# A change to a kernel

A Trainium2 kernel in Tile. Each change is traced through the code before it is run; then its result is given, and at the end why.

## The inputs

From the reference program:

~~~python
D_MODEL = 1024
BATCH = 1
SEQ = 1024
DEPTH = 1
HEAD_DIM = 64
ATTN_WIDTH = D_MODEL // 2
N_ATTN_HEADS = ATTN_WIDTH // HEAD_DIM
N_KV_HEADS = 2
GQA_GROUP = N_ATTN_HEADS // N_KV_HEADS
KV_WIDTH = N_KV_HEADS * HEAD_DIM
N_BRANCH = 3
MLP_WIDTH = D_MODEL - ATTN_WIDTH
MLP_GROUP_DIM = 64
N_MLP_GROUPS = MLP_WIDTH // MLP_GROUP_DIM
MIX_WIDTH = ATTN_WIDTH + MLP_WIDTH
IN_SIZES = (ATTN_WIDTH, KV_WIDTH, KV_WIDTH, KV_WIDTH, KV_WIDTH, KV_WIDTH, KV_WIDTH,
            N_BRANCH * N_ATTN_HEADS, MLP_WIDTH, MLP_WIDTH)
IN_WIDTH = sum(IN_SIZES)
CMP_LEN = 32
CMP_STRIDE = 16
CMP_HIDDEN = 256
SLC_LEN = 64
SLC_TOPK = 16
WINDOW = 512
QBLK = 64
CHUNK = 128
D_FF = -(-8 * D_MODEL // (3 * 256)) * 256
ALPHA = (2.0 * DEPTH) ** 0.25
BETA = (8.0 * DEPTH) ** -0.25
LN_EPS = 1e-5
NEG = -1e30
FORCED_SCORE = 1e6
kernel_name = "hymba_nsa_gmlp_deepnorm_adaln"
_first_inputs = setup_inputs
_narrow_inputs = setup_inputs
~~~

The reference program's inputs, by name, type and shape:

~~~text
x: float32 [1, 1024, 1024]
c: float32 [1, 1024]
w_ada: float32 [1, 1024, 6144]
b_ada: float32 [1, 6144]
w_in: float32 [1, 1024, 2328]
cmp_pos: float32 [1, 2, 32, 64]
cmp_w1: float32 [1, 2, 2048, 256]
cmp_w2: float32 [1, 2, 256, 64]
vn_g: float32 [1, 512]
vn_b: float32 [1, 512]
w_s: float32 [1, 8, 128, 128]
b_s: float32 [1, 8, 128]
out_g: float32 [1, 1024]
w_o: float32 [1, 1024, 1024]
ln1_g: float32 [1, 1024]
ln1_b: float32 [1, 1024]
w1: float32 [1, 1024, 2816]
w3: float32 [1, 1024, 2816]
w2: float32 [1, 2816, 1024]
ln2_g: float32 [1, 1024]
ln2_b: float32 [1, 1024]
~~~

## The kernel

This version passes the check below. Parts that the changes do not touch are left out, as marked.

~~~python
from contextlib import ExitStack
import concourse.bass as bass
import concourse.tile as tile
from concourse import mybir
from concourse.masks import make_identity
from concourse._compat import with_exitstack
F32 = mybir.dt.float32
F32R = mybir.dt.float32r
AF = mybir.ActivationFunctionType
ALU = mybir.AluOpType
AX = mybir.AxisListType.X
PSUM = bass.MemoryType.PSUM
S = 1024
D = 1024
NT = 8
NK = 8
NH = 8
# ... lines 18 to 22 left out
SLOPE = [2.0 ** -(h + 1) for h in range(NH)]
OFF = {"q": 0, "kc": 512, "vc": 640, "ksl": 768, "vsl": 896, "kwn": 1024, "vwn": 1152, "gt": 1280, "u": 1304, "v": 1816}
def f(ap):
    return ap.bitcast(F32)
@with_exitstack
def hymba_kernel(ctx, tc, x, c, w_ada, b_ada, w_in, cmp_pos, cmp_w1, cmp_w2, vn_g, vn_b, w_s, b_s,
# ... lines 29 to 31 left out
    w_ada, w_in, w_o, w1, w3, w2 = w_ada[0], w_in[0], w_o[0], w1[0], w3[0], w2[0]
    dma = nc.sync.dma_start
    def dump(name, ap):
        if dbg is not None and name in dbg:
            dma(dbg[name], ap)
    cst = ctx.enter_context(tc.tile_pool(name="cst", bufs=1))
    blk = ctx.enter_context(tc.tile_pool(name="blk", bufs=1))
# ... lines 39 to 46 stand in the diff
    def load(o, i, la=4):
        d = dma(o, i)
        if len(marks) >= la:
            tc.add_manual_dep(d.ins, marks[-la].name,
                              mybir.DependencyInfo(mybir.DependencyClass.NoSync, mybir.DependencyReason.DATA), reason="pace")
        return d
    def RAW(nm="raw"):
        cnt[0] += 1
        return blk.tile([128, 1024], F32, tag="raw", name=f"{nm}{cnt[0]}", bufs=NR)
    cnt = [0]
    def B(shape=(128, 1024), dt=F32, nm="b"):
        cnt[0] += 1
        return blk.tile(list(shape), dt, tag="b", name=f"{nm}{cnt[0]}", bufs=NB)
    def H2(dt=F32, tag="h2", bufs=4):
        tag, bufs = ("pt", 4) if tag[:2] == "pt" else ("h2", 4)
        cnt[0] += 1
        return sml.tile([128, 512], dt, tag=tag, name=f"{tag}{cnt[0]}", bufs=bufs)
    def G(nm="g"):
        cnt[0] += 1
        return psg.tile([128, 512], F32, tag="g", name=f"{nm}{cnt[0]}", bufs=3)
    def mm3(o, lh, rh, start, stop, mk=True):
        nc.tensor.matmul(o, lh[0], rh[0], start=start, stop=False)
        nc.tensor.matmul(o, lh[0], rh[1], start=False, stop=False)
        r = nc.tensor.matmul(o, lh[1], rh[0], start=False, stop=stop)
        if stop and mk:
            mark(r)
    def rnd(e, o, i):
        if e == "A":
            nc.scalar.activation(o, i, AF.Copy)
        elif e == "P":
            nc.gpsimd.tensor_scalar(o, i, 1.0, 0.0, ALU.mult, ALU.add)
        else:
            nc.vector.tensor_copy(o, i)
    def sub(e, o, i, h):
        (nc.gpsimd if e == "P" else nc.vector).tensor_tensor(o, i, f(h), ALU.subtract)
    ident = cst.tile([128, 128], F32, name="ident")
    make_identity(nc, ident)
    ones = cst.tile([128, 128], F32, name="ones")
    nc.vector.memset(ones, 1.0)
    mhalf = cst.tile([128, 1], F32, name="mhalf")
    nc.vector.memset(mhalf, -0.5)
# ... lines 88 to 112 stand in the diff
    nc.vector.tensor_copy(cols, pc[:, 0:88])
    bcol, l1g, l1b, og, bs = cols[:, 8:56], cols[:, 56:64], cols[:, 64:72], cols[:, 72:80], cols[:, 80:88]
    cact = cst.tile([128, 8], F32, name="cact")
# ... lines 116 to 171 stand in the diff
            raw = RAW()
            for (s0, s1, d0) in j0:
                load(raw[:, :per * n].rearrange("p (k n) -> p k n", n=n)[:, :m, d0:d0 + s1 - s0],
                    src[k0 * 128:(k0 + m) * 128, s0:s1].rearrange("(k p) n -> p k n", p=128))
            h, l = B(dt=F32R, nm="wH"), B(dt=F32R, nm="wL")
            rnd(eh, h[:, :m * n], raw[:, :m * n])
            sub(el, l[:, :m * n], raw[:, :m * n], h[:, :m * n])
            for i in range(m):
                res.append((h[:, i * n:(i + 1) * n], l[:, i * n:(i + 1) * n]))
        return res
    def proj_ts(t, w, n, o):
        sl = slice(t * 128, (t + 1) * 128)
        for k in range(NK):
            mm3(o, (hH[k][:, sl], hL[k][:, sl]), w[k], k == 0, k == NK - 1)
    def proj_ws(w, hf, o):
        cs = slice(hf * 512, hf * 512 + 512)
# ... lines 188 to 193 left out
    dma(vnb, vn_b[0:1].to_broadcast([128, 512]))
    def g64(ap):
        return ap.rearrange("p (g d) -> p g d", d=64)
    def bc64(ap, n):
        return ap.unsqueeze(2).to_broadcast([128, n, 64])
    ws_raw = B(nm="ws")
# ... lines 200 to 224 stand in the diff
        nc.vector.tensor_scalar(st[:, 0:8], st[:, 0:8], 1.0 / 64, None, ALU.mult)
        nc.gpsimd.tensor_tensor(g64(gv), g64(gv), bc64(st[:, 0:8], 8), ALU.subtract)
        sq = H2(tag="sq", bufs=2)
        nc.scalar.activation(sq, gv, AF.Square)
        nc.vector.tensor_reduce(out=st[:, 8:16], in_=g64(sq), op=ALU.add, axis=AX)
        rstd(st[:, 8:16], st[:, 8:16], 8, 1.0 / 64)
# ... lines 231 to 239 stand in the diff
        if t % 2 == 0:
            yb = B(nm="ym")
            ym += [yb[:, 0:512], yb[:, 512:1024]]
            ym_blocks = yb
# ... lines 244 to 263 stand in the diff
        nc.scalar.activation(sq[:, :n * 64], y, AF.Square)
        nc.vector.tensor_reduce(out=st[:, 0:n], in_=g64(sq[:, :n * 64]), op=ALU.add, axis=AX)
        rstd(st[:, 0:n], st[:, 0:n], n, 1.0 / 64)
        e.tensor_tensor(g64(y), g64(y), bc64(st[:, 0:n], n), ALU.mult)
    for t in range(NT):
        st = sml.tile([128, 16], F32, name="st")
# ... lines 270 to 317 stand in the diff
    kcL = cst.tile([128, 2, 64], F32R, name="kcL")
    vcm = [cst.tile([128, 128], F32R, name=f"vcm{i}") for i in range(2)]
    for a in range(2):
        wk = split_w_ws(w_in, OFF["kc" if a == 0 else "vc"])
        kT = B(nm="kT")
        for hf in range(2):
# ... lines 324 to 329 stand in the diff
            nc.vector.memset(bv[:, :, :, 63:64], 0.0)
            for lp in range(2):
                for kv in range(2):
                    src = kT[kv * 64:kv * 64 + 64, :]
                    base = src[:, q * 16 + lp:q * 16 + lp + 1]
                    iv = bass.AP(tensor=base.tensor, offset=base.offset, ap=[list(base.ap[0]), [2, 8], [16, 63]])
                    pv = posT[kv * 64:kv * 64 + 64, a * 32 + q * 16 + lp:a * 32 + q * 16 + lp + 15:2]
# ... lines 337 to 339 left out
        for q in range(2):
# ... lines 341 to 343 left out
            for l4 in range(0, 8, 4):
                raw = RAW()
                r0 = (q * 8 + l4) * 128
                load(raw.rearrange("p (l n) -> p l n", l=4), cmp_w1[0, a, r0:r0 + 512].rearrange("(l p) n -> p l n", p=128))
                cH, cL = B(dt=F32R, nm="cH"), B(dt=F32R, nm="cL")
                rnd("P", cH, raw)
                sub("V", cL, raw, cH)
                for l in range(4):
                    s1 = slice((l4 + l) * 128, (l4 + l + 1) * 128)
# ... lines 353 to 370 stand in the diff
                nc.tensor.matmul(p[:, 0:128], w2d[:, i].rearrange("p a d -> p (a d)"), hT[:, i, :], start=(i == 0), stop=(i == 1))
            kf = kcH.rearrange("p v n -> p (v n)")
            rnd("A", kf, p[:, 0:128])
            sub("V", kcL.rearrange("p v n -> p (v n)"), p[:, 0:128], kf)
        else:
            for i in range(2):
                nc.tensor.matmul(p[:, 0:64], hT[:, i, :], w2a[:, i, :], start=(i == 0), stop=(i == 1))
            for kv in range(2):
                src = p[kv * 64:kv * 64 + 64, 0:64]
                for z in range(2):
                    d = vcm[kv][z * 64:z * 64 + 64]
                    rnd("A", d[:, 0:64], src)
                v0 = vcm[kv][kv * 64:kv * 64 + 64]
                for z in range(2):
                    sub("V", vcm[kv][z * 64:z * 64 + 64, 64:128], src, v0[:, 0:64])
# ... lines 386 to 407 stand in the diff
    gate = cst.tile([128, 8, 24], F32, name="gate")
    for t in range(NT):
        if t % 2 == 0:
            vb = B(dt=F32R, nm="V")
            V += [vb[:, 0:512], vb[:, 512:1024]]
        o = G("pvg")
        proj_ts(t, wvg, 280, o[:, 0:280])
        vv = V[t].rearrange("p (b z d) -> p b z d", b=4, z=2)
        ov = o[:, 0:256].rearrange("p (b d) -> p b d", d=64)
# ... lines 417 to 428 stand in the diff
        for a in range(2):
# ... lines 430 to 439 stand in the diff
            proj_ws(wq, hf, o)
            for a in range(2):
                h = pr + 4 * a
# ... lines 443 to 561 stand in the diff
    lab = B(nm="lab")
    load(lab, ln1_b[0:1].to_broadcast([128, 1024]))
    nc.gpsimd.tensor_scalar(lab, lab, ALPHA, 0.0, ALU.mult, ALU.add)
    def ln(r, z):
        st6 = sml.tile([128, 2, 6], F32, name="st6")
        mv = sml.tile([128, 4], F32, name="mv")
        for a in range(2):
            nc.vector.bn_stats(st6[:, a, :], r[:, a * 512:a * 512 + 512])
        nc.vector.bn_aggr(mv[:, 0:2], st6)
# ... lines 571 to 579 stand in the diff
            for j in range(4):
                nc.tensor.transpose(out=p[:, j * 128:(j + 1) * 128], in_=(ym[t] if a else Y[t])[:, j * 128:(j + 1) * 128],
                                    identity=ident)
            sl = slice(a * 512, a * 512 + 512)
            rnd("A", yH[:, sl], p)
# ... lines 585 to 587 left out
        for hf in range(2):
            o = G("pwo")
            cs = slice(hf * 512, hf * 512 + 512)
            for k in range(NK):
                ks = slice(k * 128, k * 128 + 128)
                mm3(o, (yH[:, ks], yL[:, ks]), (wo[k][0][:, cs], wo[k][1][:, cs]), k == 0, k == NK - 1)
# ... lines 594 to 606 stand in the diff
                    b1, b2 = B(dt=F32R, nm="h2H"), B(dt=F32R, nm="h2L")
                cs = slice((k % 2) * 512, (k % 2) * 512 + 512)
                h2H[hf, k], h2L[hf, k] = b1[:, cs], b2[:, cs]
                p = G("pz")
                for j in range(4):
                    nc.tensor.transpose(out=p[:, j * 128:(j + 1) * 128], in_=Z[hf * 4 + j][:, k * 128:(k + 1) * 128],
                                        identity=ident)
# ... lines 614 to 636 left out
    for g in range(NG):
        r1, r3 = load_up(w1, g), load_up(w3, g)
        acts = []
        for ff in range(2):
            s1 = split_up(r1, ff, "P")
# ... lines 642 to 648 stand in the diff
                    p = G("pf")
                    for k in range(NK):
                        ws = slice(k * 128, k * 128 + 128)
                        mm3(p, (w[0][:, ws], w[1][:, ws]), (h2H[hf, k], h2L[hf, k]), k == 0, k == NK - 1)
                    o.append(p)
                s = H2(tag="hf")
                nc.scalar.activation(s, o[0], AF.Silu)
                nc.vector.tensor_tensor(s, s, o[1], ALU.mult)
                rnd("P", aH[:, cs], s)
                sub("V", aL[:, cs], s, aH[:, cs])
        w2s = []
        for ff in range(2):
# ... lines 661 to 667 stand in the diff
            w2s.append((h, l))
        if g == NG - 1:
            l2g = B(nm="l2g")
            load(l2g, ln2_g[0:1].to_broadcast([128, 1024]))
            l2b = B(nm="l2b")
# ... lines 673 to 690 left out
def kernel(**inputs):
# ... lines 692 to 696 left out
    for name in _INS:
        a = _np.ascontiguousarray(inputs[name])
        arrays[f"in_{name}"] = a
        args.append(nc.dram_tensor(f"in_{name}", a.shape, mybir.dt.from_np(a.dtype), kind="ExternalInput").ap())
# ... lines 701 to 705 left out
~~~

## The check

Each version is built for the chip and then run in the instruction-level simulator with its race detector on. The run must end, and the outputs must be finite and agree with the reference within bounds. A version can fail by a data race, a semaphore race, a deadlock, NaN or inf, wrong values, a read of memory that it has not written, or a refusal by the build. The simulator fills memory that was never written with NaN and refuses most reads of bytes that still belong to an earlier tile. Tile gives a tile its slot at its first write; tiles of one tag take their slots in the order in which the code first writes them, while other ready work may be reordered; a deadlock over slots is found when the kernel is built. The race detector takes semaphore waits and drains, with what follows from them, as order. Queue order serves between TensorE's matmuls and transposes, except in the row-tile case below; on another engine it does not order a compute instruction's write after an earlier compute instruction's read, whatever the distance. It also counts as data races, when nothing orders them, two engines on one PSUM bank and 32-partition quadrant, reads included; two matmuls from different row tiles of one tiling mode into one bank and quadrant; and two Pool instructions in which different Q7 cores both read or both write the same 16 partitions, the cores being counted from each operand's start partition. A wait on an engine's compute instruction covers its earlier compute instructions. Most reads of SBUF or PSUM bytes last written under another tensor's name are refused, padding included.

## Change 1, to the kernel above

~~~diff
--- before.py
+++ after.py
@@ -39,8 +39,8 @@
     sml = ctx.enter_context(tc.tile_pool(name="sml", bufs=2))
     pss = ctx.enter_context(tc.tile_pool(name="pss", bufs=2, space=PSUM))
     psg = ctx.enter_context(tc.tile_pool(name="psg", bufs=4, space=PSUM))
-    NB = 39
-    NR = 5
+    NB = 42
+    NR = 4
     marks = []
     def mark(ins):
         marks.append(ins.ins)
@@ -88,25 +88,18 @@
     def rstd(o, v, n, scale):
         nc.vector.tensor_scalar(o, v, scale, EPS, ALU.mult, ALU.add)
         nc.gpsimd.tensor_tensor(o, o, mhalf.to_broadcast([128, n]), ALU.pow)
-    rows = cst.tile([88, 128], F32, name="rows")
+    rows = B(nm="rows")[0:88, 0:128]
     dma(rows[0:8], c.rearrange("o (k p) -> (o k) p", p=128))
     dma(rows[8:56], b_ada.rearrange("o (k p) -> (o k) p", p=128))
     dma(rows[56:64], ln1_g.rearrange("o (k p) -> (o k) p", p=128))
     dma(rows[64:72], ln1_b.rearrange("o (k p) -> (o k) p", p=128))
     dma(rows[72:80], out_g.rearrange("o (k p) -> (o k) p", p=128))
     dma(rows[80:88], b_s[0])
-    wada = []
-    def load_ada(j0, hf, k):
-        t = RAW("ada")
-        load(t.rearrange("p (a n) -> p a n", a=2),
-            w_ada[k * 128:(k + 1) * 128, j0 * 1024:(j0 + 2) * 1024].rearrange("p (a n) -> p a n", a=2)[:, :, hf * 512:(hf + 1) * 512])
-        return t
     xt = []
-    for t in range(4):
+    def load_x(t):
         xb = B(nm="x")
         dma(xb, x[t * 128:(t + 1) * 128])
         xt.append(xb)
-    ada0 = [load_ada(0, 0, k) for k in range(NK)]
     pc = G("pc")
     nc.tensor.transpose(out=pc[:, 0:88], in_=rows, identity=ident[0:88, 0:88])
     cols = cst.tile([128, 88], F32, name="cols")
@@ -116,56 +109,84 @@
     nc.scalar.activation(cact, cols[:, 0:8], AF.Tanh, scale=0.5)
     nc.vector.scalar_tensor_tensor(cact, cact, 1.0, cols[:, 0:8], ALU.add, ALU.mult)
     nc.vector.tensor_scalar(cact, cact, 0.5, None, ALU.mult)
-    def ada_acc(tiles, acc):
-        for k in range(NK):
-            if k == 0:
-                nc.vector.tensor_scalar(acc, tiles[k], cact[:, 0:1], None, ALU.mult)
-            else:
-                nc.vector.scalar_tensor_tensor(acc, tiles[k], cact[:, k:k + 1], acc, ALU.mult, ALU.add)
     mod = cst.tile([128, 4, 8], F32, name="mod")
-    def ada_cols(acc, hf, m, j0):
-        p = G("pm")
+    def ada_fma(acc, w, k):
+        if k == 0:
+            nc.vector.tensor_scalar(acc, w, cact[:, 0:1], None, ALU.mult)
+        else:
+            nc.vector.scalar_tensor_tensor(acc, w, cact[:, k:k + 1], acc, ALU.mult, ALU.add)
+    def ada_cols(acc, m, j0, c0, n):
         for a in range(2):
-            for kk in range(4):
-                o = a * 4 + kk
-                nc.tensor.matmul(p[:, o:o + 1], acc[:, a * 512 + kk * 128:a * 512 + (kk + 1) * 128], ones[:, 0:1],
-                                 start=True, stop=True)
-        for a in range(2):
+            p = G("pm")
+            for i in range(n):
+                nc.tensor.transpose(out=p[:, i * 128:(i + 1) * 128], in_=acc[:, a, i * 128:(i + 1) * 128], identity=ident)
+            o = mod[:, m + a, c0:c0 + n]
+            nc.vector.tensor_reduce(out=o, in_=p[:, 0:n * 128].rearrange("p (i q) -> p i q", q=128), op=ALU.add, axis=AX)
             j = j0 + a
-            nc.vector.scalar_tensor_tensor(mod[:, m + a, hf * 4:hf * 4 + 4], p[:, a * 4:a * 4 + 4], float(a),
-                                           bcol[:, j * 8 + hf * 4:j * 8 + hf * 4 + 4], ALU.add, ALU.add)
-    acc0 = B(nm="acc")
-    ada_acc(ada0, acc0)
-    ada_cols(acc0, 0, 0, 0)
-    ada1 = [load_ada(0, 1, k) for k in range(NK)]
-    acc1 = B(nm="acc")
-    ada_acc(ada1, acc1)
-    ada_cols(acc1, 1, 0, 0)
-    for t in range(4, 8):
-        xb = B(nm="x")
-        dma(xb, x[t * 128:(t + 1) * 128])
-        xt.append(xb)
+            nc.vector.scalar_tensor_tensor(o, o, float(a), bcol[:, j * 8 + c0:j * 8 + c0 + n], ALU.add, ALU.add)
+    wvH, wvL = [], []
+    def load_wv(k2):
+        raw = RAW()
+        dma(raw.rearrange("p (k n) -> p k n", k=2),
+            w_in[k2 * 256:(k2 + 1) * 256, OFF["v"]:OFF["v"] + 512].rearrange("(k p) n -> p k n", p=128))
+        h, l = B(dt=F32R, nm="wH"), B(dt=F32R, nm="wL")
+        rnd("A", h, raw)
+        sub("V", l, raw, h)
+        for i in range(2):
+            wvH.append(h[:, i * 512:(i + 1) * 512])
+            wvL.append(l[:, i * 512:(i + 1) * 512])
+    adat = {}
+    def load_ada_q(q):
+        for k2 in range(4):
+            t = B(nm="ada")
+            for kk in range(2):
+                r0 = (k2 * 2 + kk) * 128
+                dma(t[:, kk * 512:(kk + 1) * 512].rearrange("p (a n) -> p a n", a=2),
+                    w_ada[r0:r0 + 128, 0:2048].rearrange("p (a n) -> p a n", a=2)[:, :, q * 256:(q + 1) * 256])
+            adat[q, k2] = t
     hH = [B(dt=F32R, nm="hH") for _ in range(NK)]
     hL = [B(dt=F32R, nm="hL") for _ in range(NK)]
-    for hf in range(2):
+    def make_h(k, hf):
         cs = slice(hf * 512, hf * 512 + 512)
+        p = G("pt")
+        for j in range(4):
+            nc.tensor.transpose(out=p[:, j * 128:(j + 1) * 128], in_=xt[hf * 4 + j][:, k * 128:(k + 1) * 128],
+                                identity=ident)
+        t = H2(tag="hf")
+        nc.scalar.activation(t, p, AF.Identity, scale=mod[:, 1, k:k + 1], bias=mod[:, 0, k:k + 1])
+        rnd("P", hH[k][:, cs], t)
+        sub("V", hL[k][:, cs], t, hH[k][:, cs])
+    load_ada_q(0)
+    for t in range(4):
+        load_x(t)
+    load_wv(0)
+    for q in range(1, 4):
+        load_ada_q(q)
+        load_wv(q)
+    for t in range(4, 8):
+        load_x(t)
+    acc4 = [pss.tile([128, 2, 512], F32, tag="s", name=f"pv0_{i}") for i in range(2)]
+    for q in range(4):
+        aq = H2(tag="aq")
         for k in range(NK):
-            p = G("pt")
-            for j in range(4):
-                nc.tensor.transpose(out=p[:, j * 128:(j + 1) * 128], in_=xt[hf * 4 + j][:, k * 128:(k + 1) * 128],
-                                    identity=ident)
-            t = H2(tag="hf")
-            nc.scalar.activation(t, p, AF.Identity, scale=mod[:, 1, k:k + 1], bias=mod[:, 0, k:k + 1])
-            rnd("P", hH[k][:, cs], t)
-            sub("V", hL[k][:, cs], t, hH[k][:, cs])
-    def split_w_ws(src, j0, eh="P", el="V"):
+            ada_fma(aq, adat[q, k // 2][:, (k % 2) * 512:(k % 2) * 512 + 512], k)
+        ada_cols(aq.rearrange("p (a n) -> p a n", a=2), 0, 0, q * 2, 2)
+        for k in (2 * q, 2 * q + 1):
+            make_h(k, 0)
+            for t in range(4):
+                sl = slice(t * 128, (t + 1) * 128)
+                mm3(acc4[t // 2][:, t % 2, :], (hH[k][:, sl], hL[k][:, sl]), (wvH[k], wvL[k]), k == 0, k == NK - 1)
+    for k in range(NK):
+        make_h(k, 1)
+    wv = list(zip(wvH, wvL))
+    def split_w_ws(src, j0, eh="A", el="V"):
         raw = RAW()
         load(raw.rearrange("p (k n) -> p k n", k=NK), src[:, j0:j0 + 128].rearrange("(k p) n -> p k n", p=128))
         h, l = B(dt=F32R, nm="wH"), B(dt=F32R, nm="wL")
         rnd(eh, h, raw)
         sub(el, l, raw, h)
         return h, l
-    def split_w_ts(src, j0, n, per, eh="P", el="V"):
+    def split_w_ts(src, j0, n, per, eh="A", el="V"):
         res = []
         for k0 in range(0, NK, per):
             m = min(per, NK - k0)
@@ -200,25 +221,69 @@
     dma(ws_raw.rearrange("p (g s) -> p g s", g=8), w_s[0].rearrange("g t s -> t g s"))
     nc.gpsimd.affine_select(out=ws_raw.rearrange("p (g s) -> p g s", g=8), in_=ws_raw.rearrange("p (g s) -> p g s", g=8),
                             pattern=[[0, 8], [-1, 128]], compare_op=ALU.is_ge, fill=0.0, base=0, channel_multiplier=1)
-    wsH, wsL = B(dt=F32R, nm="wsH"), B(dt=F32R, nm="wsL")
+    bg = []
+    def bgstep(n=1):
+        for _ in range(n):
+            if bg:
+                bg.pop(0)()
+    def ada_tiles(view, acc):
+        def one(k):
+            t = RAW("ada")
+            load(t.rearrange("p (a n) -> p a n", a=2), view[k * 128:(k + 1) * 128].rearrange("p (a n) -> p a n", a=2)
+                 if len(view.shape) == 2 else view[k * 128:(k + 1) * 128], 3)
+            ada_fma(acc(), t, k)
+        for k in range(NK):
+            bg.append(lambda k=k: one(k))
+    def lazy(nm):
+        c_ = []
+        def get():
+            if not c_:
+                c_.append(B(nm=nm))
+            return c_[0]
+        return get
+    rowt = {}
+    def ada_row(j, nm):
+        acc = lazy("acc")
+        ada_tiles(w_ada[:, j * 1024:(j + 1) * 1024], acc)
+        def fin():
+            br = RAW("br")
+            load(br[0:1], b_ada[0:1, j * 1024:(j + 1) * 1024])
+            nc.vector.tensor_tensor(acc()[0:1], acc()[0:1], br[0:1], ALU.add)
+            o = rowt[nm] = B(nm=nm)
+            for hf in range(2):
+                p = G("pr")
+                nc.tensor.matmul(p, ones, acc()[:, hf * 512:hf * 512 + 512], start=True, stop=True)
+                nc.vector.tensor_scalar(o[:, hf * 512:hf * 512 + 512], p, 1.0, None, ALU.add)
+        bg.append(fin)
+    ada_row(2, "g1r")
+    for hf in range(2):
+        acc_ = lazy("acc")
+        ada_tiles(w_ada[:, 3072:5120].rearrange("p (a n) -> p a n", a=2)[:, :, hf * 512:(hf + 1) * 512], acc_)
+        bg.append(lambda hf=hf, acc_=acc_: ada_cols(acc_().rearrange("p (a n) -> p a n", a=2), 2, 3, hf * 4, 4))
+    A2 = cst.tile([128, 8], F32, name="A2")
+    B2 = cst.tile([128, 8], F32, name="B2")
+    def fin_ab():
+        nc.vector.tensor_tensor(A2, l1g, mod[:, 3, :], ALU.mult)
+        nc.vector.tensor_tensor(B2, l1b, mod[:, 3, :], ALU.mult)
+        nc.vector.tensor_tensor(B2, B2, mod[:, 2, :], ALU.add)
+    bg.append(fin_ab)
+    wsT = B(nm="wsT")
     for a in range(2):
         p = G("pws")
         for g in range(4):
             nc.tensor.transpose(out=p[:, g * 128:(g + 1) * 128], in_=ws_raw[:, (a * 4 + g) * 128:(a * 4 + g + 1) * 128],
                                 identity=ident)
-        sl = slice(a * 512, a * 512 + 512)
-        rnd("A", wsH[:, sl], p)
-        sub("V", wsL[:, sl], p, wsH[:, sl])
-    wv = split_w_ts(w_in, [(OFF["v"], OFF["v"] + 512, 0)], 512, 2)
-    vnH = [[None] * 2 for _ in range(2)]
-    vnL = [[None] * 2 for _ in range(2)]
+        rnd("A", wsT[:, a * 512:a * 512 + 512], p)
+    vn = [None] * 4
     for t in range(NT):
-        a, b = t // 4, t % 4
-        if b % 2 == 0:
-            vnH[a][b // 2], vnL[a][b // 2] = B(dt=F32R, nm="vnH"), B(dt=F32R, nm="vnL")
-        o = G("pv")
-        proj_ts(t, wv, 512, o)
-        gv = H2(tag="gv", bufs=2)
+        if t % 2 == 0:
+            vn[t // 2] = B(nm="vn")
+        gv = vn[t // 2][:, (t % 2) * 512:(t % 2) * 512 + 512]
+        if t < 4:
+            o = acc4[t // 2][:, t % 2, :]
+        else:
+            o = G("pv")
+            proj_ts(t, wv, 512, o)
         nc.scalar.activation(gv, o, AF.Gelu_apprx_tanh)
         st = sml.tile([128, 16], F32, name="st")
         nc.vector.tensor_reduce(out=st[:, 0:8], in_=g64(gv), op=ALU.add, axis=AX)
@@ -231,9 +296,7 @@
         nc.vector.tensor_tensor(g64(gv), g64(gv), bc64(st[:, 8:16], 8), ALU.mult)
         nc.gpsimd.tensor_tensor(gv, gv, vng, ALU.mult)
         nc.gpsimd.tensor_tensor(gv, gv, vnb, ALU.add)
-        sl = slice((b % 2) * 512, (b % 2) * 512 + 512)
-        rnd("A", vnH[a][b // 2][:, sl], gv)
-        sub("V", vnL[a][b // 2][:, sl], gv, vnH[a][b // 2][:, sl])
+        bgstep()
     wu = split_w_ts(w_in, [(OFF["u"], OFF["u"] + 512, 0)], 512, 2)
     ym = []
     for t in range(NT):
@@ -244,20 +307,18 @@
         o = G("pu")
         proj_ts(t, wu, 512, o)
         nc.scalar.activation(ym[t], o, AF.Gelu_apprx_tanh)
+        bgstep()
         if t % 2 == 0:
             continue
-        a, b2 = t // 4, (t % 4) // 2
-        vh, vl = vnH[a][b2], vnL[a][b2]
+        vv = vn[t // 2].rearrange("p (n g d) -> p n g d", n=2, d=64)
         for g in range(0, 8, 4):
-            o = pss.tile([128, 1024], F32, tag="s", name=f"psv{t}_{g}")
+            o = G("psv")
             for gg in range(4):
-                oo = o[:, gg * 256:gg * 256 + 128]
-                ws = slice((g + gg) * 128, (g + gg + 1) * 128)
-                pick = lambda v: v.rearrange("p (n g d) -> p n g d", n=2, d=64)[:, :, g + gg, :]
-                mm3(oo, (wsH[:, ws], wsL[:, ws]), (pick(vh), pick(vl)), True, True, False)
+                nc.tensor.matmul(o[:, gg * 128:(gg + 1) * 128], wsT[:, (g + gg) * 128:(g + gg + 1) * 128], vv[:, :, g + gg, :],
+                                 start=True, stop=True)
             for gg in range(4):
                 yv = ym_blocks.rearrange("p (n g d) -> p n g d", n=2, d=64)[:, :, g + gg, :]
-                nc.vector.scalar_tensor_tensor(yv, o[:, gg * 256:gg * 256 + 128].rearrange("p (n d) -> p n d", d=64),
+                nc.vector.scalar_tensor_tensor(yv, o[:, gg * 128:(gg + 1) * 128].rearrange("p (n d) -> p n d", d=64),
                                                bs[:, g + gg:g + gg + 1], yv, ALU.add, ALU.mult)
     def rms(y, n, st, e):
         sq = H2(tag="sq", bufs=2)
@@ -270,48 +331,14 @@
         rms(ym[t], 8, st, nc.gpsimd)
     for t in range(NT):
         dump(f"ym{t}", ym[t])
-    def ada_sec(j0):
-        accs = []
-        for hf in range(2):
-            acc = B(nm="acc")
-            ada_acc([load_ada(j0, hf, k) for k in range(NK)], acc)
-            accs.append(acc)
-        return accs
-    def load_ada1(j, k):
-        t = RAW("ada")
-        load(t, w_ada[k * 128:(k + 1) * 128, j * 1024:(j + 1) * 1024])
-        return t
-    def ada_row(j, o):
-        acc = B(nm="acc")
-        ada_acc([load_ada1(j, k) for k in range(NK)], acc)
-        br = RAW("br")
-        load(br[0:1], b_ada[0:1, j * 1024:(j + 1) * 1024])
-        nc.vector.tensor_tensor(acc[0:1], acc[0:1], br[0:1], ALU.add)
-        for hf in range(2):
-            p = G("pr")
-            nc.tensor.matmul(p, ones, acc[:, hf * 512:hf * 512 + 512], start=True, stop=True)
-            nc.vector.tensor_scalar(o[:, hf * 512:hf * 512 + 512], p, 1.0, None, ALU.add)
-    g1r = B(nm="g1r")
-    ada_row(2, g1r)
-    a34 = ada_sec(3)
-    for hf in range(2):
-        ada_cols(a34[hf], hf, 2, 3)
-    g2r = B(nm="g2r")
-    ada_row(5, g2r)
-    dump("mod", mod.rearrange("p a b -> p (a b)"))
-    dump("g1r", g1r)
-    A2 = cst.tile([128, 8], F32, name="A2")
-    B2 = cst.tile([128, 8], F32, name="B2")
-    nc.vector.tensor_tensor(A2, l1g, mod[:, 3, :], ALU.mult)
-    nc.vector.tensor_tensor(B2, l1b, mod[:, 3, :], ALU.mult)
-    nc.vector.tensor_tensor(B2, B2, mod[:, 2, :], ALU.add)
-    posr = cst.tile([64, 64], F32, name="posr")
+    posb = B(nm="posb")
+    posr = posb[0:64, 0:64]
     dma(posr, cmp_pos[0].rearrange("a l d -> (a l) d"))
-    posd = cst.tile([64, 2, 64], F32, name="posd")
+    posd = posb[0:64, 64:192].rearrange("p (a d) -> p a d", a=2)
     nc.vector.tensor_copy(posd[:, 0], posr)
     nc.vector.tensor_copy(posd[:, 1], posr)
     p = G("pp")
-    nc.tensor.transpose(out=p[:, 0:64], in_=posd.rearrange("p a d -> p (a d)"), identity=ident[0:64, 0:64])
+    nc.tensor.transpose(out=p[:, 0:64], in_=posb[0:64, 64:192], identity=ident[0:64, 0:64])
     posT = cst.tile([128, 64], F32, name="posT")
     nc.vector.tensor_copy(posT, p[:, 0:64])
     kcH = cst.tile([128, 2, 64], F32R, name="kcH")
@@ -324,6 +351,7 @@
             o = G("pk")
             proj_ws(wk, hf, o)
             rnd("A", kT[:, hf * 512:hf * 512 + 512], o)
+            bgstep()
         bb = [B(nm="blk") for _ in range(2)]
         for q in range(2):
             bv = bb[q].rearrange("p (l v n) -> p l v n", l=8, v=2)
@@ -353,18 +381,19 @@
                     s2 = slice(l * 256, (l + 1) * 256)
                     mm3(hid[:, 0:256], (bH[:, s1], bL[:, s1]), (cH[:, s2], cL[:, s2]),
                         q == 0 and l4 + l == 0, q == 1 and l4 + l == 7)
-        hs = sml.tile([128, 256], F32, name="hs", bufs=1)
+        cb = B(nm="cb")
+        hs = cb[:, 0:256]
         nc.scalar.activation(hs, hid[:, 0:256], AF.Gelu_apprx_tanh)
         p = G("ph")
         for i in range(2):
             nc.tensor.transpose(out=p[:, i * 128:(i + 1) * 128], in_=hs[:, i * 128:(i + 1) * 128], identity=ident)
-        hT = sml.tile([128, 2, 128], F32, name="hT", bufs=1)
-        nc.vector.tensor_copy(hT.rearrange("p a n -> p (a n)"), p[:, 0:256])
-        w2a = sml.tile([128, 2, 64], F32, name="w2a")
+        hT = cb[:, 256:512].rearrange("p (a n) -> p a n", a=2)
+        nc.vector.tensor_copy(cb[:, 256:512], p[:, 0:256])
+        w2a = cb[:, 512:640].rearrange("p (a d) -> p a d", a=2)
         dma(w2a, cmp_w2[0, a].rearrange("(i p) d -> p i d", p=128))
         p = G("pk2")
         if a == 0:
-            w2d = sml.tile([128, 2, 2, 64], F32, name="w2d")
+            w2d = cb[:, 640:896].rearrange("p (a z d) -> p a z d", a=2, z=2)
             for i in range(2):
                 nc.vector.tensor_copy(w2d[:, :, i, :], w2a)
             for i in range(2):
@@ -386,22 +415,23 @@
     dump("kcH", f(kcH.rearrange("p v n -> p (v n)")))
     dump("vc0", f(vcm[0]))
     dump("vc1", f(vcm[1]))
-    KH, KL = {}, {}
+    KHb = {(br, hf): B(dt=F32R, nm="KH") for br in range(2) for hf in range(2)}
+    KLb = {hf: B(dt=F32R, nm="KL") for hf in range(2)}
+    KH = lambda br, kv, hf: KHb[br, hf][:, kv * 512:(kv + 1) * 512]
+    KL = lambda br, hf: KLb[hf][:, br * 512:(br + 1) * 512]
     for br, nm in ((0, "ksl"), (1, "kwn")):
         wk = split_w_ws(w_in, OFF[nm])
-        KL[br] = B(dt=F32R, nm="KL")
-        for kv in range(2):
-            KH[br, kv] = B(dt=F32R, nm="KH")
         for hf in range(2):
-            cs = slice(hf * 512, hf * 512 + 512)
             o = G("pk")
             proj_ws(wk, hf, o)
             for kv in range(2):
                 ps = slice(kv * 64, kv * 64 + 64)
                 po = slice(64 - kv * 64, 128 - kv * 64)
-                rnd("A", KH[br, kv][ps, cs], o[ps])
-                sub("V", KL[br][ps, cs], o[ps], KH[br, kv][ps, cs])
-                rnd("A" if kv else "V", KH[br, kv][po, cs], o[ps])
+                kh = KH(br, kv, hf)
+                rnd("A", kh[ps], o[ps])
+                sub("V", KL(br, hf)[ps], o[ps], kh[ps])
+                rnd("A" if kv else "V", kh[po], o[ps])
+            bgstep()
     vg = [(OFF["vsl"], OFF["vsl"] + 128, 0), (OFF["vwn"], OFF["vwn"] + 152, 128)]
     wvg = split_w_ts(w_in, vg, 280, 3)
     V = []
@@ -417,12 +447,14 @@
         rnd("A", vv[:, :, 0, :], ov)
         sub("V", vv[:, :, 1, :], ov, vv[:, :, 0, :])
         nc.scalar.activation(gate[:, t, :], o[:, 256:280], AF.Tanh, scale=0.5)
+        bgstep()
     gv2 = gate.rearrange("p t g -> p (t g)")
     nc.vector.tensor_scalar(gv2, gv2, 0.5, 0.5, ALU.mult, ALU.add)
     g0 = gate[:, 0, :].rearrange("p (h b) -> p h b", b=3)[:, :, 0]
     nc.gpsimd.affine_select(out=g0, in_=g0, pattern=[[0, 8]], compare_op=ALU.is_ge, fill=0.0, base=-31, channel_multiplier=1)
     dump("gate", gv2)
-    Q = [None] * NH
+    Qb = {(kv, hf, p): B(dt=F32R, nm="Q") for kv in range(2) for hf in range(2) for p in range(2)}
+    Q = lambda h, hf: Qb[h // 4, hf, h % 4 // 2][:, (h % 2) * 512:(h % 2) * 512 + 512]
     for pr in range(4):
         raw = RAW()
         rv = raw.rearrange("p (k a n) -> p k a n", k=NK, a=2)
@@ -430,10 +462,8 @@
             j0 = (pr + 4 * a) * 64
             load(rv[:, :, a, :], w_in[:, j0:j0 + 64].rearrange("(k p) n -> p k n", p=128))
         wq = (B(dt=F32R, nm="wH"), B(dt=F32R, nm="wL"))
-        rnd("P", wq[0], raw)
+        rnd("A", wq[0], raw)
         sub("V", wq[1], raw, wq[0])
-        for a in range(2):
-            Q[pr + 4 * a] = B(dt=F32R, nm="Q")
         for hf in range(2):
             cs = slice(hf * 512, hf * 512 + 512)
             o = G("pq")
@@ -443,119 +473,194 @@
                 sc = 0.125 / SLOPE[h]
                 ps = slice(a * 64, a * 64 + 64)
                 po = slice(64 - a * 64, 128 - a * 64)
-                nc.scalar.activation(Q[h][ps, cs], o[ps], AF.Copy, scale=sc)
-                nc.vector.scalar_tensor_tensor(Q[h][po, cs], o[ps], sc, f(Q[h][ps, cs]), ALU.mult, ALU.subtract)
-    dump("Q0", f(Q[0]))
-    dump("Q5", f(Q[5]))
+                qt = Q(h, hf)
+                nc.scalar.activation(qt[ps], o[ps], AF.Copy, scale=sc)
+                nc.vector.scalar_tensor_tensor(qt[po], o[ps], sc, f(qt[ps]), ALU.mult, ALU.subtract)
+            bgstep()
     distm = B(nm="distm")
     dwc = B(nm="dwc")
-    nc.gpsimd.iota(distm, pattern=[[1, 1024]], base=-896, channel_multiplier=-1, allow_small_or_imprecise_dtypes=True)
+    def after(ins):
+        tc.add_manual_dep(ins.ins, marks[-1].name,
+                          mybir.DependencyInfo(mybir.DependencyClass.NoSync, mybir.DependencyReason.DATA), reason="pace")
+    after(nc.gpsimd.iota(distm, pattern=[[1, 1024]], base=-896, channel_multiplier=-1, allow_small_or_imprecise_dtypes=True))
     distw = dwc[:, 0:640]
     nc.gpsimd.affine_select(out=distm, in_=distm, pattern=[[-1, 1024]], compare_op=ALU.is_ge, fill=-BIG, base=896,
                             channel_multiplier=1)
     nc.gpsimd.affine_select(out=distw, in_=distm[:, 384:1024], pattern=[[1, 640]], compare_op=ALU.is_ge, fill=-BIG,
                             base=511 - 512, channel_multiplier=-1)
     distc = dwc[:, 640:760]
-    nc.gpsimd.iota(distc, pattern=[[16, 120]], base=31 - 896, channel_multiplier=-1, allow_small_or_imprecise_dtypes=True)
+    after(nc.gpsimd.iota(distc, pattern=[[16, 120]], base=31 - 896, channel_multiplier=-1, allow_small_or_imprecise_dtypes=True))
     nc.gpsimd.affine_select(out=distc, in_=distc, pattern=[[-16, 120]], compare_op=ALU.is_ge, fill=-BIG, base=896 - 31,
                             channel_multiplier=1)
     dump("distm", distm)
     dump("distw", distw)
     dump("distc", distc)
+    bgstep(100)
     def softmax(P, ps, master, slope, nm, den):
         nc.vector.tensor_tensor_reduce(out=P, in0=ps, in1=master, scale=-slope, scalar=3.0e38, op0=ALU.add, op1=ALU.min,
                                        accum_out=nm)
         nc.scalar.activation(P, P, AF.Exp, scale=-1.0, bias=nm, accum_out=den)
-    Y = []
-    for i in range(NT):
-        if i % 2 == 0:
-            yb = B(nm="y")
-            Y += [yb[:, 0:512], yb[:, 512:1024]]
-        qs = slice(i * 128, (i + 1) * 128)
-        for kv in range(2):
-            hs4 = range(kv * 4, kv * 4 + 4)
-            ot = psg.tile([128, 512], F32, tag="ot", name=f"ot{i}_{kv}", bufs=1)
-            gv3 = gate[:, i, :].rearrange("p (h b) -> p h b", b=3)[:, kv * 4:kv * 4 + 4, :]
-            kq = slice(kv * 64, kv * 64 + 64)
-            for br in (0, 2, 1):
-                st = sml.tile([128, 3, 4], F32, name="ast", bufs=4)
-                if br == 0:
-                    W, J0, J1 = 64, 0, 0
-                elif br == 1:
-                    W, J0, J1 = (i + 1) * 128, 0, i + 1
+    def rms(y, n, st, e):
+        sq = H2(tag="sq", bufs=2)
+        nc.scalar.activation(sq[:, :n * 64], y, AF.Square)
+        nc.vector.tensor_reduce(out=st[:, 0:n], in_=g64(sq[:, :n * 64]), op=ALU.add, axis=AX)
+        rstd(st[:, 0:n], st[:, 0:n], n, 1.0 / 64)
+        e.tensor_tensor(g64(y), g64(y), bc64(st[:, 0:n], n), ALU.mult)
+    ORDER = list(range(NT - 1, -1, -1))
+    units = [(i, kv, br) for i in ORDER for kv in range(2) for br in (0, 2, 1)]
+    Y = [None] * NT
+    ots, stt, PP = {}, {}, {}
+    def span(u):
+        i, kv, br = u
+        if br == 0:
+            return 0, 64
+        return (0 if br == 1 else max(0, i - 4) * 128), (i + 1) * 128
+    def gcol(i, h, br):
+        return gate[:, i, h * 3 + br:h * 3 + br + 1]
+    def stage_a(u, hh):
+        i, kv, br = u
+        hf = i // 4
+        qs = slice((i % 4) * 128, (i % 4) * 128 + 128)
+        lo, hi = span(u)
+        if br == 0:
+            ps = pss.tile([128, 1024], F32, tag="s", name=f"pc{i}_{kv}")
+            Pc = sml.tile([128, 4, 64], F32, name="Pc", bufs=2)
+            st = sml.tile([128, 3, 4], F32, name="ast", bufs=6)
+            for hh in range(4):
+                h = kv * 4 + hh
+                o = ps[:, hh * 256:hh * 256 + 256]
+                bcv = lambda a: a[:, kv:kv + 1, :].to_broadcast([128, 4, 64])
+                nc.tensor.matmul(o, Q(h, hf)[:, qs], bcv(kcH), start=True, stop=False)
+                nc.tensor.matmul(o, Q(h, hf)[:, qs], bcv(kcL), start=False, stop=True)
+            for hh in range(4):
+                h = kv * 4 + hh
+                softmax(Pc[:, hh, :], ps[:, hh * 256:hh * 256 + 64], distc[:, 56 - 8 * i:120 - 8 * i], SLOPE[h],
+                        st[:, 0, hh:hh + 1], st[:, 1, hh:hh + 1])
+            nc.vector.reciprocal(st[:, 2, :], st[:, 1, :])
+            for hh in range(4):
+                nc.gpsimd.tensor_scalar(Pc[:, hh, :], Pc[:, hh, :], st[:, 2, hh:hh + 1], gcol(i, kv * 4 + hh, 0), ALU.mult, ALU.mult)
+            PP[u, 0] = Pc
+            return
+        h = kv * 4 + hh
+        kq = slice(kv * 64, kv * 64 + 64)
+        W = hi - lo
+        if hh == 0:
+            stt[u] = sml.tile([128, 3, 4], F32, name="ast", bufs=6)
+        st = stt[u]
+        ps = pss.tile([128, 1024], F32, tag="s", name=f"ps{i}_{h}_{br}")
+        for kf in range(2):
+            a, b = max(lo, kf * 512), min(hi, kf * 512 + 512)
+            if a >= b:
+                continue
+            if b - a < 256:
+                if a == kf * 512:
+                    b = a + 256
                 else:
-                    W, J0, J1 = min(i + 1, 5) * 128, max(0, i - 4), i + 1
-                Ps = []
-                if br == 0:
-                    Pc = sml.tile([128, 4, 64], F32, name="Pc", bufs=2)
-                    ps = pss.tile([128, 1024], F32, tag="s", name=f"pc{i}_{kv}")
-                for hh, h in enumerate(hs4):
-                    if br == 0:
-                        o = ps[:, hh * 256:hh * 256 + 256]
-                        bcv = lambda a: a[:, kv:kv + 1, :].to_broadcast([128, 4, 64])
-                        nc.tensor.matmul(o, Q[h][:, qs], bcv(kcH), start=True, stop=False)
-                        nc.tensor.matmul(o, Q[h][:, qs], bcv(kcL), start=False, stop=True)
-                        P = Pc[:, hh, :]
-                        softmax(P, o[:, 0:64], distc[:, 56 - 8 * i:120 - 8 * i], SLOPE[h], st[:, 0, hh:hh + 1], st[:, 1, hh:hh + 1])
-                    else:
-                        ps = pss.tile([128, 1024], F32, tag="s", name=f"ps{i}_{h}_{br}")
-                        p0 = 128 if W == 640 else 0
-                        for n0, n1 in ((p0, min(512, max(W, 256))), (512, p0 + W)):
-                            if n1 <= n0:
-                                continue
-                            ks = slice(J0 * 128 + n0 - p0, J0 * 128 + n1 - p0)
-                            nc.tensor.matmul(ps[:, n0:n1], Q[h][:, qs], KH[br - 1, kv][:, ks], start=True, stop=False)
-                            nc.tensor.matmul(ps[:, n0:n1], Q[h][kq, qs], KL[br - 1][kq, ks], start=False, stop=True)
-                        P = B(nm="P")[:, 0:W]
-                        m = distm[:, 1024 - W:1024] if br == 1 else distw[:, 640 - W:640]
-                        softmax(P, ps[:, p0:p0 + W], m, SLOPE[h], st[:, 0, hh:hh + 1], st[:, 1, hh:hh + 1])
-                    Ps.append(P)
-                nc.vector.reciprocal(st[:, 2, :], st[:, 1, :])
-                nc.vector.tensor_tensor(st[:, 2, :], st[:, 2, :], gv3[:, :, br], ALU.mult)
-                if br == 0:
-                    nc.gpsimd.tensor_tensor(Pc, Pc, st[:, 2, :].unsqueeze(2).to_broadcast([128, 4, 64]), ALU.mult)
-                    pt = G("ptc")
-                    for hh in range(4):
-                        nc.tensor.transpose(out=pt[0:64, hh * 128:(hh + 1) * 128], in_=Pc[:, hh, :], identity=ident)
-                    pc2 = H2(dt=F32R, tag="ptH", bufs=2)
-                    rnd("A", pc2[0:64], pt[0:64])
-                    sub("V", pc2[64:128], pt[0:64], pc2[0:64])
-                    nc.tensor.matmul(ot, vcm[kv], pc2, start=True, stop=False)
-                else:
-                    for hh in range(4):
-                        nc.gpsimd.tensor_scalar(Ps[hh], Ps[hh], st[:, 2, hh:hh + 1], 0.0, ALU.mult, ALU.add)
-                    for j in range(J0, J1):
-                        pt = G("ptp")
-                        for hh in range(4):
-                            nc.tensor.transpose(out=pt[:, hh * 128:(hh + 1) * 128], in_=Ps[hh][:, (j - J0) * 128:(j - J0 + 1) * 128],
-                                                identity=ident)
-                        ph, pl = H2(dt=F32R, tag="ptH", bufs=2), H2(dt=F32R, tag="ptL", bufs=2)
-                        rnd("A", ph, pt)
-                        sub("V", pl, pt, ph)
-                        vs = V[j][:, ((br - 1) * 2 + kv) * 128:((br - 1) * 2 + kv + 1) * 128]
-                        last = br == 1 and j == J1 - 1
-                        nc.tensor.matmul(ot, vs, ph, start=False, stop=False)
-                        lastpv = nc.tensor.matmul(ot, vs, pl, start=False, stop=last)
-            mark(lastpv)
+                    a = b - 256
+            ks = slice(a - kf * 512, b - kf * 512)
+            nc.tensor.matmul(ps[:, a:b], Q(h, hf)[:, qs], KH(br - 1, kv, kf)[:, ks], start=True, stop=False)
+            nc.tensor.matmul(ps[:, a:b], Q(h, hf)[kq, qs], KL(br - 1, kf)[kq, ks], start=False, stop=True)
+        P = B(nm="P")[:, 0:W]
+        m = distm[:, 1024 - W:1024] if br == 1 else distw[:, 640 - W:640]
+        softmax(P, ps[:, lo:hi], m, SLOPE[h], st[:, 0, hh:hh + 1], st[:, 1, hh:hh + 1])
+        nc.vector.reciprocal(st[:, 2, hh:hh + 1], st[:, 1, hh:hh + 1])
+        nc.gpsimd.tensor_scalar(P, P, st[:, 2, hh:hh + 1], gcol(i, h, br), ALU.mult, ALU.mult)
+        PP[u, hh] = P
+    def stage_t(u, j):
+        i, kv, br = u
+        lo, hi = span(u)
+        pt = G("pt")
+        if br == 0:
+            for hh in range(4):
+                nc.tensor.transpose(out=pt[0:64, hh * 128:(hh + 1) * 128], in_=PP[u, 0][:, hh, :], identity=ident)
+            pc2 = H2(dt=F32R, tag="ptH")
+            rnd("A", pc2[0:64], pt[0:64])
+            sub("V", pc2[64:128], pt[0:64], pc2[0:64])
+            return pc2, None
+        for hh in range(4):
+            nc.tensor.transpose(out=pt[:, hh * 128:(hh + 1) * 128], in_=PP[u, hh][:, j * 128 - lo:(j + 1) * 128 - lo],
+                                identity=ident)
+        ph, pl = H2(dt=F32R, tag="ptH"), H2(dt=F32R, tag="ptL")
+        rnd("A", ph, pt)
+        sub("V", pl, pt, ph)
+        return ph, pl
+    def stage_v(u, j, hl):
+        i, kv, br = u
+        if br == 0:
+            ots[i, kv] = psg.tile([128, 512], F32, tag="ot", name=f"ot{i}_{kv}", bufs=1)
+            nc.tensor.matmul(ots[i, kv], vcm[kv], hl[0], start=True, stop=False)
+            return
+        ot = ots[i, kv]
+        vs = V[j][:, ((br - 1) * 2 + kv) * 128:((br - 1) * 2 + kv + 1) * 128]
+        last = br == 1 and j == i
+        nc.tensor.matmul(ot, vs, hl[0], start=False, stop=False)
+        r = nc.tensor.matmul(ot, vs, hl[1], start=False, stop=last)
+        if last:
+            mark(r)
             os_ = H2(tag="os", bufs=2)
             nc.scalar.activation(os_, ot, AF.Copy)
-            po = G("po")
-            for hh in range(4):
-                nc.tensor.transpose(out=po[:, hh * 128:(hh + 1) * 128], in_=os_[:, hh * 128:(hh + 1) * 128], identity=ident)
-            nc.vector.tensor_reduce(out=Y[i][:, kv * 256:kv * 256 + 256].rearrange("p (h d) -> p h d", d=64),
-                                    in_=po.rearrange("p (h z d) -> p h d z", z=2, d=64), op=ALU.add, axis=AX)
-        dump(f"ya{i}", Y[i])
-        st = sml.tile([128, 16], F32, name="st")
-        rms(Y[i], 8, st, nc.gpsimd)
+            ots[i, kv] = os_
+    def stage_e(i, kv):
+        po = G("po")
+        for hh in range(4):
+            nc.tensor.transpose(out=po[:, hh * 128:(hh + 1) * 128], in_=ots[i, kv][:, hh * 128:(hh + 1) * 128], identity=ident)
+        if Y[i] is None:
+            yb = B(nm="y")
+            Y[i - i % 2], Y[i - i % 2 + 1] = yb[:, 0:512], yb[:, 512:1024]
+        nc.vector.tensor_reduce(out=Y[i][:, kv * 256:kv * 256 + 256].rearrange("p (h d) -> p h d", d=64),
+                                in_=po.rearrange("p (h z d) -> p h d z", z=2, d=64), op=ALU.add, axis=AX)
+        if kv == 1:
+            st = sml.tile([128, 16], F32, name="st")
+            rms(Y[i], 8, st, nc.gpsimd)
+    asteps, csteps = [], []
+    for u in units:
+        lo, hi = span(u)
+        n = 1 if u[2] == 0 else 4
+        w = 2.0 if u[2] == 0 else (hi - lo) / 128.0
+        asteps += [(u, hh, w) for hh in range(n)]
+        csteps += [(u, j) for j in ([0] if u[2] == 0 else range(lo // 128, hi // 128))]
+    PMAX, LEAD, TL = 10, 40.0, 1
+    na, adone, cdone, live = 0, 0.0, 0.0, 0
+    emitted = {}
+    tq, eq = [], []
+    with tc.manual_schedule():
+        for n in range(len(csteps) + TL):
+            if n < len(csteps):
+                u, j = csteps[n]
+                need = units.index(u)
+                while na < len(asteps):
+                    au, hh, w = asteps[na]
+                    must = units.index(au) <= need
+                    if not must and (live >= PMAX or adone - cdone >= LEAD):
+                        break
+                    stage_a(au, hh)
+                    adone += w
+                    live += au[2] != 0
+                    na += 1
+                tq.append((u, j, stage_t(u, j)))
+            if n >= TL:
+                u, j, hl = tq.pop(0)
+                stage_v(u, j, hl)
+                lo, hi = span(u)
+                cdone += 2.0 if u[2] == 0 else 4.0
+                if u[2] and (j + 1) * 128 == hi:
+                    live -= 4
+                    if u[2] == 1:
+                        eq.append((n + 2, u[0], u[1]))
+            while eq and (n >= eq[0][0] or n == len(csteps) + TL - 1):
+                _, i, kv = eq.pop(0)
+                stage_e(i, kv)
+    ada_row(5, "g2r")
     wo = []
     for k in range(NK):
         raw = RAW("wor")
         load(raw, w_o[k * 128:(k + 1) * 128])
-        nc.vector.scalar_tensor_tensor(raw, raw, og[:, k:k + 1], g1r, ALU.mult, ALU.mult)
+        nc.vector.scalar_tensor_tensor(raw, raw, og[:, k:k + 1], rowt["g1r"], ALU.mult, ALU.mult)
         h, l = B(dt=F32R, nm="woH"), B(dt=F32R, nm="woL")
-        rnd("P", h, raw)
+        rnd("A", h, raw)
         sub("V", l, raw, h)
         wo.append((h, l))
+        bgstep(2)
     lag = B(nm="lag")
     load(lag, ln1_g[0:1].to_broadcast([128, 1024]))
     nc.gpsimd.tensor_scalar(lag, lag, ALPHA, 0.0, ALU.mult, ALU.add)
@@ -571,9 +676,9 @@
         rstd(mv[:, 2:3], mv[:, 1:2], 1, 1.0)
         nc.vector.scalar_tensor_tensor(mv[:, 3:4], mv[:, 0:1], -1.0, mv[:, 2:3], ALU.mult, ALU.mult)
         nc.scalar.activation(z, r, AF.Identity, scale=mv[:, 2:3], bias=mv[:, 3:4])
-    R, Z = [], []
+    R, Z = [None] * NT, [None] * NT
     h2H, h2L = {}, {}
-    for t in range(NT):
+    for n_, t in enumerate(ORDER):
         yH, yL = B(dt=F32R, nm="yH"), B(dt=F32R, nm="yL")
         for a in range(2):
             p = G("py")
@@ -594,13 +699,13 @@
             nc.vector.scalar_tensor_tensor(xr[:, cs], xr[:, cs], ALPHA, o, ALU.mult, ALU.add)
         z = B(nm="z")
         ln(xr, z)
-        Z.append(z)
+        Z[t] = z
         r = B(nm="R")
         nc.gpsimd.tensor_tensor(r, z, lag, ALU.mult)
         nc.gpsimd.tensor_tensor(r, r, lab, ALU.add)
-        R.append(r)
+        R[t] = r
         dump(f"R{t}", r)
-        if t % 4 == 3:
+        if n_ % 4 == 3:
             hf = t // 4
             for k in range(NK):
                 if k % 2 == 0:
@@ -642,7 +747,7 @@
             s3 = split_up(r3, ff, "P")
             aH, aL = B(dt=F32R, nm="aH"), B(dt=F32R, nm="aL")
             acts.append((aH, aL))
-            for hf in range(2):
+            for hf in (1, 0):
                 cs = slice(hf * 512, hf * 512 + 512)
                 o = []
                 for w in (s1, s3):
@@ -661,7 +766,7 @@
             raw = RAW("w2r")
             r0 = (g * 2 + ff) * 128
             load(raw, w2[r0:r0 + 128])
-            nc.vector.tensor_tensor(raw, raw, g2r, ALU.mult)
+            nc.vector.tensor_tensor(raw, raw, rowt["g2r"], ALU.mult)
             h, l = B(dt=F32R, nm="w2H"), B(dt=F32R, nm="w2L")
             rnd("P", h, raw)
             sub("V", l, raw, h)
~~~

### Trace

1. Hunks in order.
- `NB` 39→42, `NR` 5→4: pool `blk`, tags "b" and "raw".
- `rows` becomes a slice of a "b" tile; x loads wrapped in `load_x`.
- `ada_cols` uses transposes into "g"; new `load_wv`, `load_ada_q`, `make_h`; `acc4` takes both "s" slots; `split_w_*` round on ScalarE.
- Background queue `bg` (`ada_row(2)`, sections 3/4, `fin_ab`); `wsT` and `vn` plain fp32; `bgstep()` calls.
- Spatial matmul into a "g" bank, 128 columns per group.
- `posr`, `posd`, `hs`, `hT`, `w2a`, `w2d` move into "b" tiles.
- `KH`/`KL`/`Q` repacked by half of the sequence.
- iota pacing, `bgstep(100)`.
- Attention split into `stage_a/t/v/e` under `tc.manual_schedule()`, i descending.
- `ada_row(5, "g2r")` queued before the `wo` loop, `bgstep(2)` per k.
- LN loop over `ORDER`; FFN `hf` order (1, 0); `rowt["g2r"]` read.

2. SBUF per partition. `blk` grows from 44 to 46 slots of 4096 B, +8192 B. Removed: `rows` 512, `posr` 256, `posd` 512, `hs` 1024, `hT` 1024, `w2a` 2×512, `w2d` 2×1024, 6400 B together. `ast` gains 2 small slots. New total: `blk` 188416; "h2" and "pt" 16384; `Pc` 2048; small statistics under 1 KiB; printed `cst` tiles about 4.9 KiB; `vng`/`vnb` 4096 if they sit in `cst`, and their allocation is left out. With them the sum is near 216700 B, without them near 212600 B, against about 212992 B usable. The old version by the same sum is about 2000 B lower, so 214700 B with them in `cst`, which exceeds the limit of a passing version; they are then elsewhere or the limit is larger. The total cannot be formed exactly; the margin is thin.

3. PSUM. "s": 2×2 banks, `acc4` [128,2,512] is 4 KiB as before. "g" 3 banks, "ot" 1. Total 8. Each `acc4[t//2][:, t%2, :]` is its own bank, so four open groups never clear one another's bits. `start` at k=0, `stop` at k=7.

4. First phase "b" slots. Tiles in written order: `rows` 1, ada 16, x 8, `wH/wL` 8, that is 33, plus `hH/hL` two per k. `rows` frees after its transpose, each ada quarter frees 4 after its FMAs. At q=0: 32−4+4=32; q=3: still 32. `ws_raw`, `wsT`, `vn`, `acc` follow and fit in 42. `aq` in "h2" is dead after its transposes, before `make_h` takes `t`. `mod[:, a, 2q:2q+2]` is written by `ada_cols` before `make_h(2q)` reads column k. The transpose plus row sum gives the partition sum of `acc`, as the ones-matmul did; `bcol` index `j*8+c0` matches.

5. Background queue before attention: 9 + 9 + 9 + 1 = 28 entries. Steps: 8 (v) + 8 (u) + 4 (kT) + 4 (K) + 4 of the 8 in the V loop empty it. `acc_()` viewed [128,2,512] with n=4 fills `p[:, 0:512]`. `rowt["g1r"]` exists before `wo`.

6. `g2r` queue. `ada_row(5, "g2r")` appends 8 tiles and `fin`, 9 entries. `bgstep(2)` pops 2 per k: k=0..3 the tiles, k=4 `fin`. So `rowt["g2r"]` is set before the FFN traces `rowt["g2r"]`. With `NR=4`, each raw tile is consumed by VectorE/ScalarE work written right after its load; no raw cycle there. `load_up` is left out; whether it holds `r1` and `r3` in more than 4 raw slots cannot be seen. A group of 256 columns over 8 k-tiles is 2 tiles per matrix, 4 together, and the `w2r` loads come after `split_up` frees them.

7. "b" slots at attention. Are x tiles live? `xr` is defined in left-out lines. Counting the old version: `ym` 4, `g1r`, `g2r`, K 6, V 4, Q 8, `distm`, `dwc`, y 4, that is 30, plus P 4 = 34; with x held it would be 42 > 39, so x is not held. New: `ym` 4, `g1r` 1, K 6, V 4, Q 8, dist 2 = 25, plus y up to 4. `live` is checked before each step with `live >= PMAX`, so look-ahead stops at 10. A `must` step comes when the previous unit's last `stage_v` is pending (TL=1): live may hold 4 old plus 4 new = 8. Peak 29+10 = 39 ≤ 42. During the Q projection: `hH/hL` 16, `ym` 4, `g1r` 1, K 6, V 4, Q 8, `wq` 2 = 41; dist 2 are written after `marks[-1]`. Q tiles are first written progressively; `vng/vnb` are dead by then. 41 fits.

8. Score columns. u=(7,kv,2): lo=384, hi=1024; kf=0 a=384, b=512 <256 wide, a becomes 256; kf=1 512..1024; softmax reads 384:1024, all written. i=4, br=1: kf=1 a=512, b=640→768. i=0: 0..256, reads 0:128. i=5, br=2: lo=128, 128..512 and 512..768. Masks `distw[:, 640-W:640]` are aligned to hi as before. `Q(h,hf)`: one half holds hi, the other lo; `KH` duplicated on both halves; `Q[kq]×KL[kq]` with kq = kv half, where Q hi sits at `ps` for a=kv. Products hi·hi, lo·hi, hi·lo are kept. The K=64 matmul follows a full-array matmul in the same bank; consecutive K=64 matmuls of different row tiles go to different tiles.

9. "pt" slots (4). Per n: `stage_t(n)` takes 2, `stage_v(n-1)` then releases 2. At n+1 the new pair needs the slots of n−1, whose matmuls are earlier on TensorE. Peak 4, no cycle.

10. "ot" (1 buffer). The last `stage_v` of (i,kv) copies `ot` to `os_` on ScalarE; the next step's br=0 matmul needs that release. The copy is already issued and waits only on work written earlier. `stage_e` at n+2 reads `os_`, held in "h2" with `sq`: 2 of 4.

11. `Pc` (2 buffers). Look-ahead of at most 10 P tiles: after unit br0, br2 (4), br1 (8), next br0, br2 to 10. A third `Pc` would need 16 P. At i=0 the same cap holds. `ast` 6 slots exceed the 5 units in flight. "s" is released by the VectorE softmax directly behind each score.

12. `Y`: i=7 allocates `Y[6], Y[7]`; each quarter written by a reduce before `rms`. LN loop: n_=3 is t=4, hf=1, `Z[4..7]` set; n_=7 is t=0, hf=0. `cb` regions 0:256, 256:512, 512:640, 640:896 are disjoint and written before read. `bv` memset unchanged. GpSimd `tensor_scalar` with two fp32 SBUF pointer scalars from partition 0 touches no PSUM. The row 0..30 compressed gate is zeroed at i=0 through `gcol`.

13. Weighing. No certain fault appears. Open points: the SBUF total of step 2 (refusal), 41 of 42 slots in step 7 and `NR=4` with the unseen `load_up` (deadlock), and `tc.manual_schedule`. The riskiest new access is the `pt` ring at exactly four live tiles, closed by `stage_v(u, j, hl)` for n−1 standing before the next `stage_t`. The version is expected to pass.

Verdict before the run: it passes the check (chance of passing: 57 in 100).

### Result

The version passed the check.

## Why change 1 passed

A near version deadlocked:

~~~text
DeadlockException: Deadlock detected!
Tile Q300_1989 (needed by I-2205, InstActivation from kernel.py::477) is waiting for a slot of tag 'b' of pool 'blk' (bufs=39); all of that tag's slots are held by KH243_1540, KH244_1541, KH245_1542, KH246_1543, KL247_1544, KL248_1545, Q293_1982, Q294_1983, Q295_1984, Q296_1985, Q297_1986, Q298_1987, Q299_1988, V272_1716, V277_1779, V282_1853, V288_1917, g1r143_825, g2r320_2171, hH2_95, hH3_96, hH4_97, hH5_98, hH6_99, hH7_100, hH8_101, hH9_102, hL10_103, hL11_104, hL12_105, hL13_106, hL14_107, hL15_108, hL16_109, hL17_110, ym140_795, ym151_880, ym158_957, ym165_1034.
[cut]
~~~

From that version to this one (the hunks that bear on the fault; 5 others are left out):

~~~diff
--- before.py
+++ after.py
@@ -40,6 +40,6 @@
     pss = ctx.enter_context(tc.tile_pool(name="pss", bufs=2, space=PSUM))
     psg = ctx.enter_context(tc.tile_pool(name="psg", bufs=4, space=PSUM))
-    NB = 39
-    NR = 5
+    NB = 42
+    NR = 4
     marks = []
     def mark(ins):
@@ -268,5 +268,4 @@
         nc.vector.tensor_tensor(B2, B2, mod[:, 2, :], ALU.add)
     bg.append(fin_ab)
-    ada_row(5, "g2r")
     wsT = B(nm="wsT")
     for a in range(2):
@@ -648,4 +651,5 @@
                 _, i, kv = eq.pop(0)
                 stage_e(i, kv)
+    ada_row(5, "g2r")
     wo = []
     for k in range(NK):
@@ -657,4 +661,5 @@
         sub("V", l, raw, h)
         wo.append((h, l))
+        bgstep(2)
     lag = B(nm="lag")
     load(lag, ln1_g[0:1].to_broadcast([128, 1024]))
~~~

The tightest place is tag "b" of pool `blk` during the Q projection. The check gives the rule that a tile gets its slot at its first write and that a deadlock over slots is found when the kernel is built, so no program results; the tile keeps the slot until its last use, which for the holders here is a read.

The message lists 39 holders: `hH`/`hL` 16, `ym` 4, `KH`/`KL` 6, `V` 4, `Q` 7, `g1r` and `g2r`. The eighth Q tile, Q300, is first written at `pr` = 2. `hH`/`hL` are read again by `proj_ws(wq, hf, o)` at `pr` = 3, and the other holders are read in attention or later. None frees while Q300 waits.

With `g2r` held, `pr` = 3 needs 16 + 4 + 6 + 4 + 8 + 2 gate rows + 2 `wq` = 42 slots.

The passing version sets `NB = 42` and moves `ada_row(5, "g2r")` behind attention, where `bgstep(2)` in the `wo` loop drains its 9 entries. The need falls to 41, one under the limit. The move alone would leave 41 against 39 (not run).

The kernel before the change ran with 39. There each head had its own Q tile, first written per `pr`, yet the same count gives 16 + 4 + 6 + 4 + 6 + 2 gate rows + 2 `wq` = 40 when `wq` of `pr` = 3 is written, so the printed lines do not explain why 39 sufficed.

On a chip. No chip run of this version is shown, and a pass in the simulator leaves that open.

The trace in hindsight. The forecast was right. Step 7 decided it: its 41 against 42 at the Q projection recounts, and the holders in the message confirm its inference that x is not held there. Step 13 named the `pt` ring as the riskiest access; the run points at tag "b", which it listed as an open point. Step 2 is false in "printed `cst` tiles about 4.9 KiB": they sum to 4676 B before padding. Step 2 rested on the left-out `vng`/`vnb` allocation, step 6 on a guess about `load_up`, step 7 on the left-out `xr`. The pass settles SBUF space, `NR = 4` and `tc.manual_schedule` for the build and the simulator.

To carry over. When a change repacks long-lived tiles or moves background work earlier in a shared tag, list every tile that is live at the last reader of the largest group (here `hH`/`hL`), add the tiles that this reader still needs, and compare the count with `bufs`.
